# A change to a kernel

A Trainium2 kernel in raw Bass. Each change is traced through the code before it is run; then its result is given, and at the end why.

## The inputs

From the reference program:

~~~python
D_MODEL = 1024
BATCH = 1
SEQ = 256
DEPTH = 2
N_MIXERS = 2
HEAD_DIM = 64
N_HEADS = D_MODEL // HEAD_DIM
ATTN_WIDTH = N_HEADS * HEAD_DIM
ROPE_THETA = 10000.0
NORM_EPS = 1e-6
NSA_KV_HEADS = 2
NSA_GROUP = N_HEADS // NSA_KV_HEADS
NSA_KV_WIDTH = NSA_KV_HEADS * HEAD_DIM
NSA_BRANCHES = 3
CMP_LEN = 32
CMP_STRIDE = 16
CMP_HIDDEN = 256
SLC_LEN = 64
SLC_TOP = 16
WIN_LEN = 512
NSA_IN = ATTN_WIDTH + 6 * NSA_KV_WIDTH + ATTN_WIDTH + NSA_BRANCHES * N_HEADS
SLC_Q_BLOCK = 32
WIN_Q_BLOCK = 128
DIL_PATTERNS = ((128, 1), (512, 4), (2048, 16))
DIL_GROUP_HEADS = (N_HEADS - 2 * (N_HEADS // 3), N_HEADS // 3, N_HEADS // 3)
DIL_IN = 4 * ATTN_WIDTH
DIL_Q_BLOCK = 32
DEPTH_2 = 1
CONV_A_WIDTH = 512
CONV_A_K = 3
DN_HEADS = 8
DN_DK = 128
DN_DV = 128
DN_CONV_K = 5
CHUNK = 64
DN_QK = DN_HEADS * DN_DK
DN_VW = DN_HEADS * DN_DV
N_BRANCH = 2
D_FF = 2816
N_MOD = 9
EPS = 1e-6
IN_COLS = sum(SPLIT_SIZES)
SPLIT_OFFSETS = tuple(int(v) for v in np.cumsum(SPLIT_SIZES)[:-1])
def setup_inputs(seed=0):
    out = dict(first_inputs(seed))
    for name, value in second_inputs(seed + 1).items():
        if name != "x":
            out[name + "_2"] = value
    return out
def setup_inputs(seed=0):
    import zlib
    import numpy as np
    out = dict(_drawn_inputs(seed))
    spreads = {}
    factors = {'norm_g': 3.882,
     'ada_b': 3.415,
     'nsa_pe_k': 8.0,
     'nsa_pe_v': 7.076,
     'nsa_ck_w1': 3.04,
     'nsa_ck_w2': 2.987,
     'norm_ffn1_2': 5.51,
     'norm_mix_2': 2.919,
     'a_log_fwd_2': 2.958,
     'dn_norm_2': 63.535,
     'norm_ffn2_2': 21.918,
     'norm_final_2': 8.697}
    for name, (base, spread) in spreads.items():
        noise = np.random.default_rng([zlib.crc32(name.encode()), seed]).standard_normal(out[name].shape)
        drawn = base * np.exp(spread * noise) if base else spread * noise
        out[name] = jnp.asarray(drawn.astype(out[name].dtype))
    for name, factor in factors.items():
        out[name] = (out[name] * factor).astype(out[name].dtype)
    return out
~~~

## The kernel

This version passes the check below. Parts that the changes do not touch are left out, as marked.

~~~python
from contextlib import ExitStack
import numpy as np
import concourse.bass as bass
from concourse import mybir
P = 128
T = 256
TT = T // P
D = 1024
KC = D // P
NH, DH = 16, 64
G, HG = 2, 8
SCALE = DH ** -0.5
# ... lines 13 to 27 left out
CHUNKS = 2
UNIT = 512 * CHUNKS
RING = 6
# ... lines 31 to 33 left out
SUMS = 4
# ... lines 35 to 39 left out
NORMED = (("dil", 0), ("ffn1_up", 0), ("qkv", 0), ("ffn2_up", 0))
BESIDE = (("nsa", 5), ("dil", 6), ("dil", 7))
Z_OUT = {"nsa": (4, 5), "dil": (6, 7)}
# ... lines 43 to 45 left out
CMP_ADA = (4, 4, 4)
DIL_MASK = ((0, 6, "window"), (6, 11, 4), (11, 16, 16))
N_LEVELS = 6
HALF = P // 2
LINE = 512
def constants():
# ... lines 52 to 80 left out
    row, col = p[:, None] % HALF, np.arange(HALF)[None, :]
    add("ident_half", row == col)
    for lv in range(N_LEVELS):
        s = 1 << lv
        add(f"level_{lv}", (row // (2 * s) == col // (2 * s)) & (row // s != col // s))
# ... lines 86 to 92 left out
    add("four_rows", (p[:, None] % 32) == np.arange(G * NCMP)[None, :])
    return np.ascontiguousarray(np.concatenate(parts, 1)), where
# ... lines 95 to 110 stand in the diff
        self.count = {"split": 0, "pe": 0, "ada": 0}
        self.outputs = {}
# ... lines 113 to 119 stand in the diff
            first = len(self.units)
            consumer = {"ada": "ada", "pe": "pe", "gemm": "split", "ada_mix": None, "beside": None,
                        "beside_more": None}[kind]
            for i, dmas in enumerate(lots):
                if kind == "ada_mix":
                    consumer = "pe" if key[i] in ADA_ON_PE else "ada"
# ... lines 126 to 136 stand in the diff
                self.count[consumer] += 1
            units = list(range(first, len(self.units)))
            if kind == "ada":
                for u in units:
                    self.ada_at[u] = key[1]
            if kind == "ada_mix":
                for n in range(4):
                    self.outputs["ada", n] = (None, [u for u, m in zip(units, key) if m == n])
                self.ada_at.update((u, n) for u, n in zip(units, key) if n not in ADA_ON_PE)
            elif kind in ("beside", "beside_more"):
                for name in dict.fromkeys(key):
                    mine = [u for u, m in zip(units, key) if m == name]
# ... lines 149 to 160 left out
        for stage, j, units in ((*key, units) for key, (_, units) in self.outputs.items()):
# ... lines 162 to 166 left out
        for u, (_, consumer, _) in enumerate(self.units):
# ... lines 168 to 173 left out
        if key in BESIDE:
# ... lines 175 to 185 left out
def column_units(w, width_cols, kc_total, kc=CHUNKS):
    lots = []
    for k0 in range(0, kc_total, kc):
        kn = min(kc, kc_total - k0)
        dmas, at = [], 0
        for ap, c0, cn in w:
            dmas.append((ap[k0 * P:(k0 + kn) * P, c0:c0 + cn].rearrange("(k p) n -> p k n", p=P), kn, width_cols, at, cn))
# ... lines 193 to 199 stand in the diff
Z_AT = 3 * CONV_A + QKV
BA_AT = Z_AT + DN_HEADS * DN_D
GATE_W = 416
def first_stages(A):
    both = {0: ("dve", "act"), 1: ("dve", "act")}
    dve, act = {0: ("dve",), 1: ("dve",)}, {0: ("act",), 1: ("act",)}
    gated = {0: ("gated",), 1: ("gated",)}
    ada0, ada1 = A["ada_w"][0], A["ada_w"][1]
    w, o, ck, cv = A["nsa_w_in"][0], A["nsa_w_out"][0], A["nsa_ck_w1"][0], A["nsa_cv_w1"][0]
    dw, do = A["dil_w_in"][0], A["dil_w_out"][0]
    a2 = A["w_ada_2"][0]
    def ada(n):
        src = (ada0, ada1, a2)[min(n // 6, 2)]
        c = 512 * (n - 6 * min(n // 6, 2))
        return ("ada", ("ada", n), column_units([(src, c, 512)], 512, KC), None)
    def gemm(stage, j, ap, c, n, freers, kc=KC):
        return ("gemm", (stage, j), column_units([(ap, c, n)], n, kc), freers)
    order = (0, 0, 3, 0, 0, 1, 3, 1, 1, 1, 3, 2, 2, 3, 2, 2)
    lots = {n: iter(ada(n)[2]) for n in range(4)}
    s = [("ada_mix", order, [next(lots[n]) for n in order], None)]
    kw_gates = ("gemm", ("nsa", 3), column_units([(w, 1536, 256), (w, 2816, 48)], 304, KC), both)
    def beside(outputs, adas, lead):
        big = [(key, dmas) for key, ap, c in outputs for dmas in column_units([(ap, c, 512)], 512, KC)]
        small = [(("ada", n), dmas) for n in adas for dmas in ada(n)[2]]
        order = []
        for i, unit in enumerate(big):
            order += [unit] + small[lead * i:lead * (i + 1)]
        return ("beside", [key for key, _ in order], [dmas for _, dmas in order], act)
# ... lines 228 to 243 stand in the diff
    def mixed(keys, freers):
        (stage, j), *small = keys
        units = column_units([(dw, 512 * j, 512)], 512, KC)
        return ("beside", [(stage, j)] * len(units) + [("ada", n) for n in small],
                units + [next(lots[n]) for n in small], freers)
    behind = ((), (10, 10), (10, 10), (11, 11), (11, 11, 12, 12), (12, 12, 13, 13, 13, 13))
    parts = [mixed([("dil", j), *behind[j]], dve if j < 4 else act) for j in range(6)]
    s.append(("beside_more", [key for part in parts for key in part[1]], [u for part in parts for u in part[2]],
              {("dil", j): parts[j][3] for j in range(6)}))
    s.append(beside([(("dil", 6 + j), dw, 512 * (6 + j)) for j in range(2)], range(14, 16), 1))
    s += [gemm("dil_out", j, do, 512 * j, 512, gated) for j in range(2)]
    return s, ada, gemm
def second_stages(A, ada, gemm):
# ... lines 257 to 271 left out
    both = {0: ("dve", "act"), 1: ("dve", "act")}
# ... lines 273 to 305 left out
        self.eng, self.sem, self.n = eng, sem, 0
# ... lines 307 to 314 left out
def build(nc, A, const_ap, out, last_block=2):
    ctx = ExitStack()
    with ctx:
        def sb(name, shape, dtype=F32):
            return ctx.enter_context(nc.sbuf_tensor(name, shape, dtype))
        def sem(name):
            return ctx.enter_context(nc.semaphore(name))
        const = sb("const", [P, CONST_TABLE.shape[1]])
# ... lines 323 to 325 left out
        ident, ones = C("ident"), C("ones")
        c_act = sb("c_act", [P, 2 * KC])
        small_ident = sb("small_ident", [2 * KC, 2 * KC])
        mod_shift = sb("mod_shift", [P, 5, KC])
        mod_tmp = sb("mod_tmp", [P, 4])
        direct_sum = sb("direct_sum", [P, 2, 4])
# ... lines 332 to 339 stand in the diff
        lhs_hi = sb("lhs_hi", [P, KC, T], F32R)
        lhs_lo = sb("lhs_lo", [P, KC, T], F32R)
        ring = sb("ring", [P, RING, UNIT])
        x = sb("x", [P, TT, D])
        xn = sb("xn", [P, TT, D])
        ada_acc = sb("ada_acc", [P, SUMS, 512])
        gate_row = sb("gate_row", [P, 2, D])
        y_gated = xn[:, 0, :].rearrange("p (t n) -> p t n", t=2)
        left_tmp = sb("left_tmp", [P, 2, 512])
        row_scale = sb("row_scale", [P, TT, P])
# ... lines 350 to 359 left out
        bank = [ctx.enter_context(nc.psum_tensor(f"bank{i}", [P, 512], F32))[:, :] for i in range(8)]
# ... lines 361 to 377 left out
        landed = [sem(f"landed{i}") for i in range(RING)]
# ... lines 379 to 384 left out
        ada_units = sem("ada_units")
# ... lines 386 to 395 left out
        const_in = sem("const_in")
# ... lines 397 to 403 stand in the diff
        dve_chain = sem("dve_chain")
# ... lines 405 to 420 left out
        plan = Plan(stages)
# ... lines 422 to 435 left out
        stream_end = {"dve": None, "act": None, "pool": None}
        chain = {}
        def await_unit(eng, u):
            eng.wait_ge(landed[u % RING], plan.arrive[u])
        def stream_to(who, last):
            eng = ENG[who]
            if stream_end[who] is not None:
                last = min(last, stream_end[who])
            while streamed[who] <= last:
                u = streamed[who]
                streamed[who] += 1
                dmas, consumer, v = plan.units[u]
                if consumer == "split":
                    n = dmas[0][1] * dmas[0][2]
                    raw, hi, lo = ring[:, u % RING, 0:n], w_hi[:, v % SPLIT, 0:n], w_lo[:, v % SPLIT, 0:n]
                    if who == "act":
                        await_unit(eng, u)
                        if v >= SPLIT:
                            eng.wait_ge(hi_used, v - SPLIT + 1)
                            e, ordinal = plan.rest_of[plan.split_units[v - SPLIT]]
                            eng.wait_ge(lo_ready[e], ordinal + 1)
                        eng.copy(hi, raw).then_inc(hi_ready, 1)
                    elif who == plan.rest_of[u][0]:
                        eng.wait_ge(hi_ready, v + 1)
                        if v >= SPLIT:
                            eng.wait_ge(parts_used, v - SPLIT + 1)
                        eng.tensor_tensor(lo, raw, hi.bitcast(F32), ALU.subtract).then_inc(lo_ready[who], 1)
                elif consumer == "ada" and who == "dve":
                    n = plan.ada_at[u]
                    part = plan.outputs["ada", n][1].index(u)
                    if part == 0 and n >= SUMS:
                        ada_collect_up_to(COLLECTED_BEFORE.get(n, n))
                    for kk in range(CHUNKS * part, CHUNKS * (part + 1)):
                        ada_step(n, kk)
# ... lines 470 to 473 left out
        def gemm(pe, stage, j, left, ready, n, kc_total=KC):
            for _ in gemm_steps(pe, stage, j, left, ready, n, kc_total):
                pass
        def gemm_steps(pe, stage, j, left, ready, n, kc_total=KC, by_tile=0, hi_first=False):
# ... lines 478 to 579 left out
        def ada_step(n, kk):
            dve, link = nc.vector, chain["dve"]
            u = plan.outputs["ada", n][1][kk // CHUNKS]
            acc = ada_acc[:, n % SUMS, :]
            if kk == 0:
                earlier = [a for a in range(n % SUMS, n, SUMS) if a not in ADA_ON_PE]
                if earlier:
                    dve.wait_ge(ada_summed, summed_count(earlier[-1]))
            k = kk % CHUNKS
            if k == 0:
                await_unit(dve, u)
# ... lines 591 to 599 stand in the diff
                    dve.wait_ge(ada_units, plan.units[u][2])
                else:
                    link.wait()
                ins = dve.scalar_tensor_tensor(acc, w, s, acc, ALU.mult, ALU.add)
            if k < CHUNKS - 1:
                link.mark(ins)
            else:
                ins.then_inc(ada_units, 1)
        def ada_beside(n, kk):
            ada_step(n, kk)
            if kk % CHUNKS == CHUNKS - 1:
                u = plan.outputs["ada", n][1][kk // CHUNKS]
                assert all(plan.units[v][1] != "ada" and plan.rest_of.get(v, "-")[0] != "dve"
                           for v in range(streamed["dve"], u))
                streamed["dve"] = u + 1
# ... lines 615 to 618 left out
        def ada_sum(pe, n):
            _, units = plan.outputs["ada", n]
# ... lines 621 to 627 stand in the diff
                for c in range(4):
# ... lines 629 to 635 stand in the diff
            for i, u in enumerate(plan.outputs["ada", n][1]):
                if not first <= i < last:
                    continue
                await_unit(pe, u)
                for c in range(4):
                    for k in range(CHUNKS):
                        kk = CHUNKS * i + k
                        at = k * 512 + c * P
# ... lines 644 to 649 stand in the diff
            n, i, c = 8 + d // 16, d % 16 // 4, d % 4
            u = plan.outputs["ada", n][1][i]
            if c == 0:
                await_unit(pe, u)
            for k in range(CHUNKS):
                kk, at = CHUNKS * i + k, k * 512 + c * P
                mm = pe.matmul(direct_columns(c % 2)[:, n - 8, c // 2, i:i + 1], ring[:, u % RING, at:at + P],
                               c_act[:, kk:kk + 1], start=(k == 0), stop=(k == CHUNKS - 1))
# ... lines 658 to 664 left out
        def ada_collect_up_to(n):
            while collected[0] < n:
                ada_collect(ADA_ORDER[collected[0]])
        def ada_collect(n):
# ... lines 669 to 676 left out
            elif n in ADA_ON_PE:
                dve.wait_ge(pe_units, plan.units[plan.outputs["ada", n][1][-1]][2] + 1)
                dve.wait_ge(mod_ready, n)
# ... lines 680 to 686 left out
            if part < 2:
                dve.tensor_tensor(mod_shift[:, layer, half], sums, bias, ALU.add).then_inc(mod_ready, 1)
            elif part < 4:
                gain = cols[:, 0, 16 + 8 * layer + half.start:16 + 8 * layer + half.stop]
                if n in TOGETHER:
                    dve.wait_ge(mod_ready, ready_count(n) - 1)
                link(dve.tensor_tensor(mod_tmp[:, :], sums, bias, ALU.add))
                dve.scalar_tensor_tensor(mod_scale[:, layer, half], mod_tmp[:, :], 1.0, gain,
                                         ALU.add, ALU.mult).then_inc(mod_ready, 1)
            else:
                row = gate_row[:, layer % 2, 512 * (part % 2):512 * (part % 2) + 512]
                half_ffn = 0.5 if layer in (2, 4) else 1.0
                dve.tensor_scalar(row, bank[6][:, :], half_ffn, None, ALU.mult).then_inc(mod_ready, 1)
# ... lines 700 to 721 left out
        def norm0_left_dve(dve):
            dve.wait_ge(mod_ready, 4)
            for b in range(6):
                if b < 4:
                    await_turn(dve, "norm0", b)
                    if b >= 2:
                        dve.wait_ge(left_lo, LEFT_AT["norm0", b - 2] + 1)
# ... lines 729 to 736 left out
        def norm0_left_act(act):
            for b in range(4):
                act.wait_ge(turn_read["dve"], turn_count("norm0", b))
                left_round(act, left_tmp[:, b % 2, :], lhs_pair(b)[0])
        RESIDUALS = ("nsa_out", "dil_out", "ffn1_down", "mix_out", "ffn2_down")
        A_HALF, B_HALF = slice(0, 512), slice(512, D)
        def stat_at(layer, field, tt, gained=False):
            return stat[:, 6 if gained else layer + 1, field, tt:tt + 1]
        def residual_half_dve(dve, layer):
            stage = RESIDUALS[layer]
            for tt in range(TT):
# ... lines 748 to 750 left out
                dve.wait_ge(mod_ready, ready_count(6 * layer + 4))
# ... lines 752 to 766 left out
        def residual_tile_dve(dve, layer, tt):
# ... lines 768 to 770 left out
            dve.wait_ge(mod_ready, ready_count(6 * layer + 5))
# ... lines 772 to 782 left out
        def square(act, layer, tt, half, gained=False):
# ... lines 784 to 843 left out
        def shift_left_act(act, layer, tt, h):
            name, b = f"norm{layer + 1}", 2 * tt + h
            act.wait_ge(mod_ready, ready_count(6 * layer + 9))
# ... lines 847 to 862 left out
        def norm_dve(dve, layer, link):
            last, first = plan.outputs[RESIDUALS[layer], 1][1], plan.outputs[NORMED[layer]][1]
# ... lines 865 to 876 left out
        def norm_act(act, layer):
            last, first = plan.outputs[RESIDUALS[layer], 1][1], plan.outputs[NORMED[layer]][1]
# ... lines 879 to 898 left out
        def into_norm(pe, layer, left, ready, kc_total=KC):
            last = gemm_steps(pe, RESIDUALS[layer], 1, left, ready, 512, kc_total, by_tile=4)
            first = gemm_steps(pe, *NORMED[layer], from_lhs, f"norm{layer + 1}", 512, by_tile=4, hi_first=True)
# ... lines 902 to 904 left out
            if layer == 1:
                pe.wait_ge(mod_ready, 16)
# ... lines 907 to 937 left out
        def from_lhs(k, tt):
            return lhs_hi[:, k, tt * P:(tt + 1) * P], lhs_lo[:, k, tt * P:(tt + 1) * P]
        nsa = Space()
# ... lines 941 to 1111 left out
        hidden_act, hidden_spread = sem("hidden_act"), sem("hidden_spread")
# ... lines 1113 to 1121 left out
        def rope_parts(dve, key, src, heads):
# ... lines 1123 to 1125 left out
            for tt in range(TT):
                await_output(dve, *key, tt)
# ... lines 1128 to 1152 left out
        def nsa_dve(dve, link):
# ... lines 1154 to 1179 left out
            for kv, (d, pe0) in enumerate(((kc_next, 56), (vc_next, 72))):
                for g in range(G):
                    src = d[:, g, 0:CMP_STRIDE * (NCMP + 1)].rearrange("p (n s) -> p s n", s=CMP_STRIDE)
                    for h in range(2):
                        o = blocks[:, kv, 8 * h:8 * h + 8, g, :]
                        pos = cols[:, 0, pe0 + 8 * h:pe0 + 8 * h + 8].rearrange("p (j o) -> p j o", o=1)
                        ins = dve.tensor_tensor(o, src[:, 0:CMP_STRIDE:2, h:h + NCMP],
                                                pos.broadcast_to([P, 8, NCMP]), ALU.add)
                ins.then_inc(blocks_ready, 1)
            rope_parts(dve, ("nsa", 0), lambda tt: gemm_bank("nsa", 0, tt)[:, :], 8)
# ... lines 1190 to 1202 stand in the diff
            for c in range(2):
                src = hidT[:, 1, c, :].rearrange("p (g n) -> p g n", g=G)
                for g in range(G):
# ... lines 1206 to 1211 stand in the diff
                dve.tensor_copy(k_pair[rows_of, :, odd * NCMP:(odd + 1) * NCMP],
                                bank[6][rows_of, 256:256 + G * NCMP].rearrange("p (g n) -> p g n", g=G))
            for g in range(G):
                n = HG * NCMP
                ins = dve.tensor_tensor(v_blocks[0:n, g, :, :],
                                        bank[7][0:n, 256 + g * DH:256 + (g + 1) * DH].rearrange(
                                            "p (o d) -> p o d", o=1).broadcast_to([n, HG, DH]),
                                        C("head_block")[0:n, :].rearrange("p (h o) -> p h o", o=1).broadcast_to([n, HG, DH]),
# ... lines 1220 to 1238 left out
            some_ada(CMP_ADA[1])
# ... lines 1240 to 1245 left out
            if turn_reader("pc") == "dve":
                n = HG * NCMP
# ... lines 1248 to 1253 stand in the diff
                dve.tensor_tensor(nsa_o[:, tt, HG * g:HG * g + HG, :],
# ... lines 1255 to 1261 stand in the diff
                gt = gates.rearrange("p t (h b) -> p t h b", b=3)[:, :, HG * g + h:HG * g + h + HP, branch]
                link(dve.tensor_tensor(nsa_att.weight[:, grp, :, :], nsa_att.rden[:, grp, :, :], gt, ALU.mult))
# ... lines 1264 to 1267 left out
                dve.tensor_tensor(o_part[:, grp % 2, :, :, :], nsa_att.results(grp),
                                  weight.broadcast_to([P, TT, HP, DH]), ALU.mult).then_inc(nsa_att.pv_read, 1)
# ... lines 1270 to 1275 left out
            def first_half():
                dve.wait_ge(o_added, 4)
# ... lines 1278 to 1284 stand in the diff
            dve.wait_ge(nsa_att.pv_read, last + 1)
            link(dve.tensor_tensor(o, o, o_part[:, last % 2, :, :, :], ALU.add))
# ... lines 1287 to 1294 left out
            ada_collect_up_to(10)
        def await_rotation(act, j, tt):
            act.wait_ge(bank_free["dve", tt], plan.free_count("dve", tt, plan.outputs["nsa", j][0]))
        def nsa_act(act):
# ... lines 1299 to 1315 left out
            def hidden_parts(kv):
                act.wait_ge(pe_units, plan.units[plan.outputs["cmp", kv][1][-1]][2] + 1)
                act.copy(hid_parts[:, kv, :], bank[6 + kv][:, 0:CMP_HIDDEN]).then_inc(hid_copied, 1)
            def hidden_rows(kv):
                act.wait_ge(hid_turned, kv + 1)
# ... lines 1321 to 1327 stand in the diff
                    act.copy(q_plain[:, tt, 8 * j:8 * j + 8, :], gemm_bank("nsa", j, tt).rearrange(
                        "p (h d) -> p h d", d=DH)).then_inc(bank_free["act", tt], 1)
# ... lines 1330 to 1334 left out
            stream_end["act"] = None
            hidden_parts(1)
# ... lines 1337 to 1342 stand in the diff
            act.activation(p_cmp, s_cmp, ACT.Exp, scale=SCALE).then_inc(cmp_exp, 1)
# ... lines 1344 to 1371 left out
        def silu_z(act, stage, z):
            first = (stage, Z_OUT[stage][0])
            for tt in range(TT):
                act.wait_ge(bank_free["act", tt], plan.free_count("act", tt, plan.outputs[first][0]))
# ... lines 1376 to 1407 left out
        def by_halves(pe, stage, name, ready, src, products, vectors, columns_read=0):
# ... lines 1409 to 1420 left out
            for n in vectors:
                for _ in range(8):
                    next(steps)
                ada_sum(pe, n)
            for _ in steps:
                pass
        def nsa_pe(pe):
            def project(j, n=512):
                gemm(pe, "nsa", j, from_lhs, "norm0", n)
            def turn_keys(name, src):
                turn(pe, name, 0, [(src[:, tt, g, :, :].rearrange("p a d -> p (a d)"), P, P, g * T + tt * P)
# ... lines 1432 to 1438 stand in the diff
                        at = (2 * CHUNKS * u + k) * G * NCMP
                        mm = pe.matmul(bank[6 + kv][32 * k:32 * k + 32, 0:CMP_HIDDEN], block_rows[:, kv, at:at + 32],
                                       ring[:, unit % RING, k * CMP_HIDDEN:(k + 1) * CMP_HIDDEN], start=(u == 0), stop=(u == 3))
                    mm.then_inc(pe_units, 1)
            def hidden_rows(kv):
                pe.wait_ge(hid_copied, kv + 1)
                for c in range(2):
                    mm = pe.matmul(bank[6 + kv][:, HID_AT + c * G * NCMP:HID_AT + (c + 1) * G * NCMP],
                                   hid_parts[:, kv, c * P:(c + 1) * P], C("four_rows"), start=True, stop=True)
                mm.then_inc(hid_turned, 1)
            def some(steps, n):
                for _ in range(n):
                    next(steps)
# ... lines 1452 to 1457 left out
            steps = gemm_steps(pe, "nsa", 0, from_lhs, "norm0", 512)
            some(steps, 24)
            turn_keys("kc", kc2)
            turn_keys("vc", vc2)
            some(steps, 24)
            hidden_parts(0)
            steps = gemm_steps(pe, "nsa", 1, from_lhs, "norm0", 512)
            some(steps, 12)
            hidden_rows(0)
            pe.wait_ge(rope_done, 2)
# ... lines 1468 to 1478 stand in the diff
                pe.wait_ge(bank_free["act", tt], plan.free_count("act", tt, o1))
            def plain_rows(tt, c):
                return q_plain[:, tt, 2 * c:2 * c + 2, :].rearrange("p h d -> p (h d)")
# ... lines 1482 to 1488 stand in the diff
                pe.matmul(bank[6][:, 256:256 + n], w2k[:, c, :, :].rearrange("p a d -> p (a d)"), hidT[:, 0, c, :],
# ... lines 1490 to 1501 left out
            for tt in range(TT):
                for c in range(KC):
                    at = (tt * KC + c) * 2 * NCMP
# ... lines 1505 to 1515 stand in the diff
                if i >= 2:
                    pe.wait_ge(cmp_pv_read, i - 1)
                pe.matmul(bank[6 + i % 2][:, :], p_cmpT[0:HG * NCMP, tt, g, :],
# ... lines 1519 to 1525 stand in the diff
            await_banks(pe, "nsa", 4)
            pe.wait_ge(cmp_pv_read, 4)
# ... lines 1528 to 1534 stand in the diff
        dil_z = dil.take(TT, D)
# ... lines 1536 to 1540 left out
        def dil_mask(h):
            kind = [m for a, b, m in DIL_MASK if a <= h < b][0]
            return C(f"mask_{kind}")
# ... lines 1544 to 1548 left out
        def dil_dve(dve, link):
# ... lines 1550 to 1557 left out
            def weigh(grp):
# ... lines 1559 to 1561 left out
                dve.tensor_tensor(dil_o[:, :, HP * grp:HP * (grp + 1), :], dil_att.results(grp),
                                  weight.broadcast_to([P, TT, HP, DH]), ALU.mult).then_inc(dil_att.pv_read, 1)
# ... lines 1564 to 1628 left out
        def dil_pe(pe):
# ... lines 1630 to 1641 left out
            pe.wait_ge(mod_ready, 12)
            await_banks(pe, "dil", 4)
            await_banks(pe, "dil", 5)
            products = beside_products(pe, "dil", (6, 7), "norm1", 12)
# ... lines 1646 to 1989 left out
        def mix_pool(pool):
# ... lines 1991 to 1998 left out
            pool.tensor_tensor(k_len.rearrange("p t h -> p (t h)"), qk_sum[:, 1, :, :].rearrange("p t h -> p (t h)"),
                               C("half").broadcast_to([P, n]), ALU.pow).then_inc(k_len_ready, 1)
            pool.wait_ge(k_len_ready, 2)
            pool.tensor_tensor(qs, qs, C("minus_half").broadcast_to([P, n]), ALU.pow).then_inc(k_len_ready, 1)
# ... lines 2003 to 2017 left out
        def mix_pe(pe):
# ... lines 2019 to 2035 left out
            pe.wait_ge(mod_ready, 24)
# ... lines 2037 to 2169 left out
        def delta_pe(pe):
# ... lines 2171 to 2175 left out
            for r in range(ROUNDS):
                for n, a in ORDER:
# ... lines 2178 to 2184 left out
                    mm.then_inc(d["rows"], 1)
                for n, a in ORDER:
# ... lines 2187 to 2199 left out
                    mm.then_inc(d["products"], 1)
                pe.wait_ge(d["decay"], at_head(r, 0, 0))
                fill(pe, lanes[0].bank[3], 5)
                for n, L in enumerate(lanes):
                    pe.wait_ge(d["first"], at_lane(r, n))
                    in_halves(pe, L.bank[0], L.Y, lambda half, m: ident[half, half]).then_inc(d["first_turned"], 1)
# ... lines 2206 to 2285 left out
        def delta_dve(dve, link):
# ... lines 2287 to 2289 left out
            for r in range(ROUNDS):
# ... lines 2291 to 2293 left out
                for n, a in ORDER:
                    L = lanes[n]
                    dve.wait_ge(d["rows"], at_head(r, n, a))
# ... lines 2297 to 2302 left out
                def system(n, a):
                    L, h = lanes[n], head(r, n, a)
                    kk = L.bank[0]
                    dve.wait_ge(d["decay"], at_head(r, n, a))
                    dve.wait_ge(d["products"], at_head(r, n, a))
# ... lines 2308 to 2329 left out
                for n, L in enumerate(lanes):
                    dve.wait_ge(d["level"], masked_level(r, n, 0))
                    dve.tensor_tensor(L.Y, C("ident_half").rearrange("p (o i) -> p o i", o=1).broadcast_to([P, 8, HALF]),
                                      L.level[:, 0, :, :], ALU.subtract).then_inc(d["first"], 1)
                ada_steps(0)
                for s in range(1, LV + 1):
                    if s > 1:
                        ada_steps(s - 1)
                    for n, L in enumerate(lanes):
# ... lines 2339 to 2343 left out
                        if s == 1:
                            dve.wait_ge(d["first"], at_lane(r, n))
# ... lines 2346 to 2439 left out
        def delta_pool(pool):
            for r in range(ROUNDS):
                for s in range(LV + 1):
                    for n, L in enumerate(lanes):
                        if s == 0:
                            pool.wait_ge(d["blocks"], at_lane(r, n))
                        if s == 2:
                            pool.wait_ge(d["first"], at_lane(r, n))
# ... lines 2448 to 2465 left out
        def second_act(act):
            ffn_act(act, "ffn1")
            norm_act(act, 2)
            for i, name in enumerate(("a_log_fwd_2", "a_log_bwd_2", "dt_bias_fwd_2", "dt_bias_bwd_2")):
                act.dma_start(head_row[:, 8 * i:8 * i + 8], A[name][0].partition_broadcast(P)).then_inc(rows_in, 16)
            act.dma_start(dn_gain, A["dn_norm_2"][0].partition_broadcast(P)).then_inc(rows_in, 16)
# ... lines 2472 to 2474 left out
            act.dma_start(last_gain, A["norm_final_2"].partition_broadcast(P)).then_inc(gain_in, 16)
# ... lines 2476 to 2515 left out
        def _(sp):
            for u, (dmas, consumer, _) in enumerate(plan.units):
                if u == FIRST_UNITS:
                    sp.wait_ge(c_in, 48)
                if u >= RING:
                    _, who, ordinal = plan.units[u - RING]
                    if who == "split":
                        engine, ordinal = plan.rest_of[u - RING]
# ... lines 2524 to 2539 stand in the diff
            for tt in range(TT):
                for e in ("dve", "act"):
                    sp.wait_ge(out_done[e], tt + 1)
                sp.dma_start(out[0, tt * P:(tt + 1) * P, :], result[:, tt, :]).then_inc(stored, 16)
            sp.wait_ge(stored, 16 * TT)
        @block.scalar
        def _(act):
            at = 0
            for i, (ap, n) in enumerate(param_rows(A)):
                if i == 2:
                    a, b = CONST_AT["ident"][0], CONST_AT["ident"][0] + 2 * KC
                    act.dma_start(small_ident[:, :], const_ap[0:2 * KC, a:b]).then_inc(c_in, 16)
                    act.dma_start(x[:, :, :], A["x"][0].rearrange("(t p) d -> p t d", p=P)).then_inc(x_in, 16)
# ... lines 2553 to 2556 left out
                act.dma_start(rows[at:at + n, 0, :], ap).then_inc(c_in if i < 2 else params_in, 16)
                at += n
            act.dma_start(rows[0:120, 1, :], A["conv_dn_2"][0].rearrange("k (r c) -> (k r) c", c=P)).then_inc(params_in, 16)
            act.dma_start(rows[0:24, 2, :], A["ada_b"][0].rearrange("(r c) -> r c", c=P)).then_inc(params_in, 16)
            act.dma_start(rows[24:48, 2, :], A["ada_b"][1].rearrange("(r c) -> r c", c=P)).then_inc(params_in, 16)
            act.dma_start(rows[48:120, 2, :], A["b_ada_2"][0].rearrange("(r c) -> r c", c=P)).then_inc(params_in, 16)
            norm0_act(act)
            act.dma_start(const[:, FIRST_CONST:], const_ap[:, FIRST_CONST:]).then_inc(const_in, 16)
            for twice in range(2):
                act.dma_start(w2k[:, :, twice, :], A["nsa_ck_w2"][0].rearrange("(c p) d -> p c d", p=P)).then_inc(w2_in, 16)
            act.dma_start(w2v, A["nsa_cv_w2"][0].rearrange("(c p) d -> p c d", p=P)).then_inc(w2_in, 16)
# ... lines 2568 to 2572 left out
            act.dma_start(first_gain, A["final_g"].partition_broadcast(P)).then_inc(gain_in, 16)
            norm_act(act, 1)
            second_act(act)
        @block.gpsimd
# ... lines 2577 to 2584 stand in the diff
        @block.vector
        def _(dve):
            link = chain["dve"] = Chain(dve, dve_chain)
            dve.wait_ge(c_ready, 1)
            stream_to("dve", plan.outputs["ada", 0][1][1])
            norm0_dve(dve, link)
            stream_to("dve", plan.outputs["ada", 0][1][-1])
            dve.wait_ge(cols_done, 1)
# ... lines 2593 to 2607 left out
        def _(pe):
            pe.wait_ge(c_in, 48)
            pe.transpose(bank[7][:, 0:2 * KC], rows[0:2 * KC, 0, :], small_ident[:, :]).then_inc(c_turned, 1)
# ... lines 2611 to 2613 left out
            pe.wait_ge(params_in, 16 * (len(param_rows(A)) + 2))
            pe.transpose(bank[7][:, 0:100], rows[0:100, 0, :], ident[0:100, 0:100])
            pe.transpose(bank[7][:, P:P + 120], rows[0:120, 1, :], ident[0:120, 0:120])
            pe.transpose(bank[7][:, 2 * P:2 * P + 120], rows[0:120, 2, :], ident[0:120, 0:120]).then_inc(cols_done, 1)
# ... lines 2618 to 2663 left out
~~~

## The check

Each version is built for the chip and then run in the instruction-level simulator with its race detector on. The run must end, and the outputs must be finite and agree with the reference within bounds. A version can fail by a data race, a semaphore race, a deadlock, NaN or inf, wrong values, a read of memory that it has not written, or a refusal by the build. The simulator fills memory that was never written with NaN and refuses most reads of bytes that still belong to an earlier tile.

## Change 1, to the kernel above

~~~diff
--- before.py
+++ after.py
@@ -95,16 +95,11 @@
 CONST_TABLE, CONST_AT = constants()
 FIRST_CONST = 2 * P + 2
 ADA_ON_PE = (3, 8, 9)
-ADA_ORDER = (0, 1, 2, 3, 4, 6, 7, 8, 9, 5, *range(10, 30))
+ADA_ORDER = tuple(range(30))
 def ready_count(n):
     return ADA_ORDER.index(n) + 1
 def summed_count(n):
     return sum(a not in ADA_ON_PE for a in ADA_ORDER[:ready_count(n)])
-def is_gate(n):
-    return n % 6 >= 4
-def ada_source(A, n):
-    layer = min(n // 6, 2)
-    return layer, 512 * (n - 6 * layer)
 class Plan:
     def __init__(self, stages):
         self.units = []
@@ -113,7 +108,6 @@
         self.freers = []
         self.pair, self.prev, last, self.next_pair = [], [], {}, 1
         self.ada_at = {}
-        self.gate_at = {}
         self.slot_total = [0] * RING
         self.arrive = []
         for kind, key, lots, freers in stages:
@@ -126,11 +120,6 @@
                 elif kind in ("beside", "beside_more"):
                     consumer = "split" if key[i][0] != "ada" else "pe" if key[i][1] in ADA_ON_PE else "ada"
                 slot = len(self.units) % RING
-                if consumer == "ada":
-                    n = key[i][1] if kind in ("beside", "beside_more") else key[i] if kind == "ada_mix" else key[1]
-                    if is_gate(n) and n not in self.gate_at.values():
-                        self.gate_at[len(self.units)] = n
-                        self.slot_total[slot] += 16
                 self.slot_total[slot] += 16 * len(dmas)
                 self.arrive.append(self.slot_total[slot])
                 self.units.append((dmas, consumer, self.count[consumer]))
@@ -193,7 +182,7 @@
             at += cn
         lots.append(dmas)
     return lots
-ARENA = 21264
+ARENA = 21392
 UP_AT = 2048
 LAST_BLOCK = 2
 QKV = 3 * DN_HEADS * DN_D
@@ -228,16 +217,16 @@
     first_cmp, second_cmp = [("pe", ("cmp", i), column_units([(c, 0, 256)], 256, 16, 2 * CHUNKS), None)
                              for i, c in enumerate((ck, cv))]
     s += [gemm("nsa", 2, w, 1024, 512, both), ada(4), kw_gates]
-    s += [gemm("nsa", 0, w, 0, 512, both), first_cmp]
+    s += [gemm("nsa", 0, w, 0, 512, both), ada(5), first_cmp]
     s += [gemm("nsa", 1, w, 512, 512, both), second_cmp]
     s += [gemm("nsa", 4, w, 1792, 512, act), ada(6), ada(7)]
     big = column_units([(w, 2304, 512)], 512, KC)
-    lots = {n: iter(ada(n)[2]) for n in (5, 8, 9)}
-    small = (8, 8, 8, 8, 5, 9, 9, 5, 5, 9, 9, 5)
+    lots = {n: iter(ada(n)[2]) for n in (8, 9)}
+    small = (8, 8, 8, 8, 9, 9, 9, 9)
     order, units = [], []
     for i, unit in enumerate(big):
-        order += [("nsa", 5)] + [("ada", n) for n in small[3 * i:3 * i + 3]]
-        units += [unit] + [next(lots[n]) for n in small[3 * i:3 * i + 3]]
+        order += [("nsa", 5)] + [("ada", n) for n in small[2 * i:2 * i + 2]]
+        units += [unit] + [next(lots[n]) for n in small[2 * i:2 * i + 2]]
     s.append(("beside", order, units, act))
     s += [gemm("nsa_out", j, o, 512 * j, 512, gated) for j in range(2)]
     lots = {n: iter(ada(n)[2]) for n in range(10, 14)}
@@ -332,8 +321,7 @@
         mod_scale = sb("mod_scale", [P, 5, KC])
         stat = sb("stat", [P, 7, 3, TT])
         one_column = sb("one_column", [P, 31])
-        rows = sb("rows", [P, 4, P])
-        gate_bias = rows.rearrange("p r c -> p (r c)")
+        rows = sb("rows", [P, 3, P])
         cols = sb("cols", [P, 3, P])
         sb("to_line", [P, -(-nc.sbuf_base // LINE) * LINE // 4 - nc.sbuf_base // 4])
         assert nc.sbuf_base % LINE == 0
@@ -397,7 +385,6 @@
         cols_done = sem("cols_done")
         cols_ready = sem("cols_ready")
         c_ready = sem("c_ready")
-        bias_cleared = sem("bias_cleared")
         ada_summed = sem("ada_summed")
         mod_ready = sem("mod_ready")
         direct_read = sem("direct_read")
@@ -591,9 +578,7 @@
             w = ring[:, u % RING, k * 512:(k + 1) * 512]
             c = (0 if n < 12 else KC) + kk
             s = c_act[:, c:c + 1]
-            if kk == 0 and is_gate(n):
-                ins = dve.scalar_tensor_tensor(acc, w, s, gate_bias, ALU.mult, ALU.add)
-            elif kk == 0:
+            if kk == 0:
                 ins = dve.tensor_scalar(acc, w, s, None, ALU.mult)
             else:
                 if k == 0:
@@ -621,7 +606,7 @@
             pe.wait_ge(ada_units, plan.units[units[-1]][2] + 1)
             if n >= SUMS:
                 first = TOGETHER[n][0] if n in TOGETHER else n
-                pe.wait_ge(mod_ready, ready_count(4) if n == 5 else ready_count(first) - 1)
+                pe.wait_ge(mod_ready, ready_count(first) - 1)
             acc = ada_acc[:, n % SUMS, :]
             sums = sum_columns(n)
             if n % 6 < 4:
@@ -629,7 +614,12 @@
                     mm = pe.matmul(sums[:, c:c + 1], acc[:, c * P:(c + 1) * P], ones[:, 0:1],
                                    start=True, stop=True)
             else:
-                mm = pe.matmul(bank[6][:, :], ones, acc, start=True, stop=True)
+                for c in range(4):
+                    r = 4 * n + c
+                    mm = pe.matmul(bank[6][:, c * P:(c + 1) * P], ones, acc[:, c * P:(c + 1) * P],
+                                   start=True, stop=False)
+                    mm = pe.matmul(bank[6][:, c * P:(c + 1) * P], bias_pick(r), rows[0:120, 2, :],
+                                   start=False, stop=True)
             mm.then_inc(ada_summed, 1)
         def ada_direct(pe, n, first, last):
             acc = bank[n][:, 0:16]
@@ -644,6 +634,8 @@
                         mm = pe.matmul(acc[:, 4 * i + c:4 * i + c + 1], ring[:, u % RING, at:at + P],
                                        c_act[:, kk:kk + 1], start=(k == 0), stop=(k == CHUNKS - 1))
                 mm.then_inc(pe_units, 1)
+        def bias_pick(r):
+            return ident[0:120, r:r + 1].broadcast_to([120, P])
         def direct_columns(parity):
             return bank[2 + parity][:, 3 * P:3 * P + 16].rearrange("p (n i c) -> p n c i", n=2, c=2)
         def ada_direct_product(pe, d):
@@ -1190,13 +1182,14 @@
             stream_to("dve", plan.outputs["nsa", 1][1][2])
             read_turns("dve", "ks", lambda b: ksT.rearrange("p g t -> p (g t)"), [0])
             stream_to("dve", plan.outputs["nsa", 1][1][3])
-            stream_end["dve"] = plan.outputs["nsa", 4][1][1]
+            ada_collect_up_to(6)
+            stream_end["dve"] = plan.outputs["nsa", 1][1][-1]
             rope_parts(dve, ("nsa", 1), lambda tt: gemm_bank("nsa", 1, tt)[:, :], 8)
             stream_end["dve"] = None
             ada_done = [0]
             def some_ada(n):
                 for _ in range(n):
-                    ada_beside((6, 7, 5)[ada_done[0] // 8], ada_done[0] % 8)
+                    ada_beside((6, 7)[ada_done[0] // 8], ada_done[0] % 8)
                     ada_done[0] += 1
             read_turns("dve", "qp", lambda b: qpT[:, 2 * b:2 * b + 2, :].rearrange("p c t -> p (c t)"), range(2))
             dve.wait_ge(hidden_act, 2)
@@ -1206,6 +1199,7 @@
                     ins = dve.tensor_copy(hid_rep[:, c, g, :, :], src[:, g:g + 1, :].broadcast_to([P, HG, NCMP]))
             ins.then_inc(hidden_spread, 1)
             read_turns("dve", "qp", lambda b: qpT[:, 2 * b:2 * b + 2, :].rearrange("p c t -> p (c t)"), range(2, 4))
+            stream_to("dve", plan.outputs["nsa", 4][1][1])
             dve.wait_ge(cmp_kv_done, 1)
             for odd in range(2):
                 rows_of = slice(DH * odd, DH * odd + DH)
@@ -1248,6 +1242,7 @@
                 await_turn(dve, "pc")
                 dve.tensor_copy(p_cmpT.rearrange("p t g q -> p (t g q)")[0:n, :],
                                 turn_bank("pc")[0:n, :]).then_inc(turn_read["dve"], 1)
+            some_ada(CMP_ADA[2])
             for i in range(4):
                 tt, g = i // 2, i % 2
                 dve.wait_ge(cmp_pv_done, i + 1)
@@ -1255,7 +1250,6 @@
                                   bank[6 + i % 2].rearrange("p (h d) -> p h d", d=DH),
                                   w_cmp[:, tt, HG * g:HG * g + HG].rearrange("p (h o) -> p h o", o=1).broadcast_to([P, HG, DH]),
                                   ALU.mult).then_inc(cmp_pv_read, 1)
-            some_ada(CMP_ADA[2])
             def weigh(grp):
                 g, branch, h = grp // 4, 1 + grp // 2 % 2, HP * (grp % 2)
                 nsa_att.reciprocal(dve, grp, link)
@@ -1278,7 +1272,7 @@
                 gated(0)
             n_before = ada_done[0]
             def ada_in_attention(i):
-                some_ada(n_before + (24 - n_before) * (i + 1) // 32 - ada_done[0])
+                some_ada(n_before + (16 - n_before) * (i + 1) // 32 - ada_done[0])
             nsa_att.dve(dve, link, weigh, ada_in_attention, lambda: None, first_half)
             last = nsa_att.groups - 1
             o = nsa_o[:, :, NH - HP:NH, :]
@@ -1321,7 +1315,7 @@
                 act.activation(hidT[:, kv, :, :].rearrange("p c n -> p (c n)"),
                                bank[6 + kv][:, HID_AT:HID_AT + 2 * G * NCMP], ACT.Silu).then_inc(hidden_act, 1)
             for j in range(2):
-                stream_end["act"] = (plan.outputs["nsa", 1][1][-1], plan.outputs["nsa", 4][1][1])[j]
+                stream_end["act"] = plan.outputs["nsa", 1][1][-1]
                 for tt in range(TT):
                     await_output(act, "nsa", j, tt)
                     await_rotation(act, j, tt)
@@ -1337,6 +1331,7 @@
             read_turns("act", "qp", lambda b: qpT[:, 2 * b:2 * b + 2, :].rearrange("p c t -> p (c t)"), range(2))
             hidden_rows(1)
             read_turns("act", "qp", lambda b: qpT[:, 2 * b:2 * b + 2, :].rearrange("p c t -> p (c t)"), range(2, 4))
+            stream_to("act", plan.outputs["nsa", 4][1][1])
             read_turns("act", "qr", lambda b: qrT[:, 2 * b:2 * b + 2, :].rearrange("p c t -> p (c t)"), range(4))
             stream_to("act", plan.outputs["nsa", 4][1][3])
             act.wait_ge(cmp_shifted, 1)
@@ -1432,7 +1427,7 @@
                                    for g in range(G) for tt in range(TT)])
             def hidden_parts(kv):
                 pe.wait_ge(blocks_ready, kv + 1)
-                pe.wait_ge(mod_ready, ready_count(4))
+                pe.wait_ge(mod_ready, 5 + kv)
                 for u, unit in enumerate(plan.outputs["cmp", kv][1]):
                     await_unit(pe, unit)
                     for k in range(2 * CHUNKS):
@@ -1468,11 +1463,12 @@
             turn_keys("ks", ks2)
             pe.wait_ge(rope_done, 4)
             turn_keys("kw", kw2)
+            some(steps, 24)
+            pe.wait_ge(hidden_act, 1)
+            ada_sum(pe, 5)
             for _ in steps:
                 pass
             hidden_parts(1)
-            steps = gemm_steps(pe, "nsa", 4, from_lhs, "norm0", 512)
-            some(steps, 12)
             n = G * NCMP
             o1 = plan.outputs["nsa", 1][0]
             for tt in range(TT):
@@ -1482,7 +1478,6 @@
             turn_tokens(pe, "qp", plain_rows, range(2))
             hidden_rows(1)
             turn_tokens(pe, "qp", plain_rows, range(2, 4))
-            some(steps, 12)
             pe.wait_ge(hidden_act, 2)
             pe.wait_ge(w2_in, 48)
             for c in range(2):
@@ -1505,11 +1500,12 @@
                     mm = pe.matmul(bank[6][:, at:at + 2 * NCMP], qpT[:, c, tt * P:(tt + 1) * P], k_pair[:, c // 4, :],
                                    start=True, stop=True)
             mm.then_inc(cmp_scored, 1)
-            some(steps, 12)
+            steps = gemm_steps(pe, "nsa", 4, from_lhs, "norm0", 512)
+            some(steps, 24)
             pe.wait_ge(cmp_exp, 1)
             turn(pe, "pc", 0, [(p_cmp[:, tt, HG * g:HG * g + HG, :].rearrange("p h n -> p (h n)"), P, HG * NCMP,
                                 (2 * tt + g) * P) for tt in range(TT) for g in range(G)])
-            some(steps, 4)
+            some(steps, 8)
             await_turns_read(pe, "pc", [0])
             for i in range(4):
                 tt, g = i // 2, i % 2
@@ -1519,7 +1515,7 @@
                           v_blocks[0:HG * NCMP, g, :, :].rearrange("p h d -> p (h d)"),
                           start=True, stop=True).then_inc(cmp_pv_done, 1)
                 if i % 2:
-                    some(steps, 4)
+                    some(steps, 8)
             await_turns_read(pe, "qr", range(4))
             await_banks(pe, "nsa", 0)
             await_banks(pe, "nsa", 1)
@@ -1528,7 +1524,7 @@
             products = beside_products(pe, "nsa", (5,), "norm0", 0)
             nsa_att.pe(pe, products, 48 - BEHIND, lead=1, before_turn=lambda j: ada_direct_product(pe, j))
             by_halves(pe, "nsa_out", "nsa_o", 0, lambda tt, c: nsa_o[:, tt, 2 * c:2 * c + 2, :].rearrange("p h d -> p (h d)"),
-                      products, (6, 7, 5), 2)
+                      products, (6, 7), 2)
             into_norm(pe, 0, from_lhs, "nsa_o")
         dil = Space(nsa_rope_end)
         dil_q, dil_k, dil_v = [dil.take(TT, NH, DH) for _ in range(3)]
@@ -2524,16 +2520,6 @@
                         sp.wait_ge(lo_ready[engine], ordinal + 1)
                     else:
                         sp.wait_ge({"pe": pe_units, "ada": ada_units}[who], ordinal + 1)
-                if u in plan.gate_at:
-                    n = plan.gate_at[u]
-                    layer, c = ada_source(A, n)
-                    earlier = [v for v in plan.gate_at if v < u]
-                    if earlier:
-                        sp.wait_ge(ada_units, plan.units[earlier[-1]][2] + 1)
-                    else:
-                        sp.wait_ge(bias_cleared, 1)
-                    row = (A["ada_b"][0], A["ada_b"][1], A["b_ada_2"][0])[layer].rearrange("(o c) -> o c", o=1)
-                    sp.dma_start(gate_bias[0:1, :], row[:, c:c + 512]).then_inc(landed[u % RING], 16)
                 for src, kn, width, at, cn in dmas:
                     dst = ring[:, u % RING, 0:kn * width].rearrange("p (k n) -> p k n", k=kn)[:, :, at:at + cn]
                     sp.dma_start(dst, src).then_inc(landed[u % RING], 16)
@@ -2577,8 +2563,6 @@
         def _(pool):
             pool.wait_ge(first_const_in, 16)
             norm0_pool(pool)
-            pool.wait_ge(cols_done, 1)
-            pool.memset(gate_bias, 0.0).then_inc(bias_cleared, 1)
             nsa_pool(pool)
             dil_pool(pool)
             second_pool(pool)
~~~

### Trace

1. Hunks in order.
- `ADA_ORDER` becomes `range(30)`; `is_gate` and `ada_source` go.
- `Plan` loses `gate_at` and its extra 16 on `slot_total`.
- `ARENA` goes from 21264 to 21392.
- Stages: `ada(5)` moves between `("nsa", 0)` and `first_cmp`. The `("nsa", 5)` beside stage holds only 8 and 9, two small units per big one.
- `rows` shrinks to `[P, 3, P]`; `gate_bias` and `bias_cleared` go.
- `ada_step` starts every sum with `tensor_scalar`.
- `ada_sum` waits `ready_count(first) - 1` and adds the gate bias in bank 6 by matmul through `bias_pick`.
- DVE: `ada_collect_up_to(6)`, stream bounds, `some_ada` over `(6, 7)`, `some_ada(CMP_ADA[2])` earlier, 16 in place of 24 in `ada_in_attention`.
- ACT: stream bounds.
- PE: `hidden_parts` waits `5 + kv`; `ada_sum(pe, 5)` sits inside `("nsa", 1)`; the `("nsa", 4)` steps are regrouped; `by_halves` takes `(6, 7)`.
- SP loses the bias DMA; Pool loses the memset.

2. Space. `rows` loses 128 words, 512 bytes, exactly one `LINE`, so the padding of `to_line` is unchanged. If `ARENA` is in words, it takes those 128 back. The sum is level.

3. Bias matmul. `r = 4 * n + c`. For n = 4, r is 16..19 in the rows of `ada_b[0]`. For n = 10, r is 40..43, in `rows[24:48]`. For n = 29, r ends at 119, the last row of `rows[48:120]`. PE waits `params_in` before its transposes, so rows 0..119 are written. `bias_pick(r)` is an [120, 128] selector, and its product with `rows[0:120, 2, :]` is row r on all 128 partitions. Shapes and values agree.

4. Could the start of quarter c+1 spoil quarter c? The Trainium skill (PSUM page) says `first_mm` clears the bits of the whole bank, not the data. Each quarter finishes its pair before the next starts, and PE writes land in issue order. This is closed by the loop order.

5. Counts. PE now sums 0, 1, 2, 4, 5, 6, 7. `summed_count(5)` = 5, and 5 is the fifth. `ready_count(5)` = 6. `ada_step(5)` reuses slot 1, whose earlier user is 1. The constants 12, 16 and 24 on `mod_ready` are unaffected, since the two orders agree from 10 on. `slot_total` and the DMAs of SP lose the same 16, so `landed` stays consistent.

6. Bank 6 around sum 5. PE waits `hidden_act` >= 1 before `ada_sum(pe, 5)`, so the hidden rows of kv 0 are read. `hidden_parts(1)` waits `mod_ready` >= 6, which is the read of bank 6 by `ada_collect(5)`. The DVE collect comes after streaming `("nsa", 1)` unit 3, while PE needs 12 + 24 = 36 steps, units 0 to 2. The ACT call `hidden_rows(0)`, which raises `hidden_act` to 1, is left out.

7. Steps of `("nsa", 4)`: 24 + 8 + 8 + 8 = 48. Before: 12 + 12 + 12 + 4 + 4 + 4 = 48. The count holds.

8. Ring order now. Number the stages from `("nsa", 4)`: units 0..3, `ada 6` 4..7, `ada 7` 8..11, then the beside stage. With `small = (8, 8, 8, 8, 9, 9, 9, 9)`: 12 big0, 13 and 14 are 8[0], 8[1], 15 big1, 16 and 17 are 8[2], 8[3], 18 big2, and so on. SP issues in this order, and unit u waits for u - 6, as `RING = 6`. So 16 waits for 10 = `ada 7` unit 2, and 17 waits for 11 = `ada 7` unit 3. Both are freed by `ada_units`, which DVE raises after every second `ada_beside`.

9. When does DVE free them? `CMP_ADA = (4, 4, 4)`. With one use of each entry, 12 steps are done before attention: all 8 of `ada 6` and 4 of `ada 7`, so `n_before = 12`. The first use is in a left-out line. In attention, the target after call i is `12 + 4 * (i + 1) // 32`. At i = 0 it is 12, at i = 7 it is 13, at i = 15 it is 14, at i = 31 it is 16. Unit 10 is complete at 14, so i = 15. Unit 11 is complete at 16, so i = 31, the last call.

10. When does PE need them? `before_turn` runs `ada_direct_product(pe, j)`, with `n = 8 + d // 16`, `i = d % 16 // 4` and `c = d % 4`. At `c == 0` it runs `await_unit(pe, u)`. d = 0 awaits unit 13, d = 4 unit 14, d = 8 unit 16, d = 12 unit 17. So before turn 8 PE waits for unit 16, which SP holds until DVE call 15. Before turn 12 it waits for unit 17, held until call 31.

11. Can DVE reach call 15 while PE stands before turn 8? The body of `nsa_att.dve` is left out. What is printed: both sides count 32 items (d covers 2 x 16, the DVE fraction is over 32), `lead=1` on PE, and `weigh` depends on results made by PE. DVE would have to run seven items past the PE turns, and at turn 12 nineteen items.

12. The same arithmetic on the version before, as a test. The old small order gives 12 big0, 13..15 8[0..2], 16 big1, 17 8[3]. d = 8 awaits unit 15, which needs unit 9, already freed at 12 steps. d = 12 awaits unit 17, which needs unit 11 at 16 steps: `12 + 12 * (i + 1) // 32` reaches 16 at i = 10, before turn 12. Unit 16 needs unit 10 at 14 steps, i = 5. Its `("nsa", 5)` product falls near turn 12. All hold, so the model fits the passing version and only the new pacing breaks it.

13. The rest. Big units are freed by the splitting engines, and `ada 9` units come later, so neither relieves the wait: SP is in order behind units 16 and 17. The moved `some_ada(CMP_ADA[2])` only changes when the twelfth step is done.

14. Weighing. Bias, counts, space and bank 6 close. The new pacing of `ada 7` spreads four steps over 32 calls, while the ring puts the direct units 8[2] and 8[3] six places behind it. PE waits on `landed`, SP on `ada_units`, DVE on PE. The forecast is a deadlock in the NSA attention. The remaining doubt is in the left-out attention body and in any further `some_ada` call.

Verdict before the run: it deadlocks (chance of passing: 32 in 100).

### Result

The version deadlocked.

~~~text
DeadlockException: Deadlock detected!
simulate(): machine quiescent with 45 timeline(s) still parked — deadlock:
  core 0 I-1200: parked on SemWait { wait: SyncWait { sync_type: semaphore, id: 162, ant_name: Some("nsa_att_probs_turned"), wait_mode: sem_ge_imm, wait_value: Some(9), wait_reg: None }, receive_overhead_ns: 8 }
  core 0 I-185: parked on SemWait { wait: SyncWait { sync_type: semaphore, id: 114, ant_name: Some("ada_units"), wait_mode: sem_ge_imm, wait_value: Some(27), wait_reg: None }, receive_overhead_ns: 0 }
  core 0 I-3254: parked on SemWait { wait: SyncWait { sync_type: semaphore, id: 166, ant_name: Some("nsa_att_pv_read"), wait_mode: sem_ge_imm, wait_value: Some(2), wait_reg: None }, receive_overhead_ns: 35 }
  core 0 I-3874: parked on SemWait { wait: SyncWait { sync_type: semaphore, id: 162, ant_name: Some("nsa_att_probs_turned"), wait_mode: sem_ge_imm, wait_value: Some(10), wait_reg: None }, receive_overhead_ns: 11 }
  core 0 I-7282: parked on SemWait { wait: SyncWait { sync_type: semaphore, id: 104, ant_name: Some("landed4"), wait_mode: sem_ge_imm, wait_value: Some(176), wait_reg: None }, receive_overhead_ns: 29 }
[cut]
~~~

## Trying a fix

Steps 8 to 11 found this fault. `ada_units` at 27 is SP holding direct unit 16 until `ada 7` unit 2, the fourteenth step, is read; `landed4` at 176 is PE's `await_unit` before turn 8; `probs_turned` at 9 waits behind it. The repair must restore the earlier pace.

~~~diff
--- before.py
+++ after.py
@@ -1273,5 +1273,5 @@
             n_before = ada_done[0]
             def ada_in_attention(i):
-                some_ada(n_before + (16 - n_before) * (i + 1) // 32 - ada_done[0])
+                some_ada(min(16, n_before + (24 - n_before) * (i + 1) // 32) - ada_done[0])
             nsa_att.dve(dve, link, weigh, ada_in_attention, lambda: None, first_half)
             last = nsa_att.groups - 1
~~~

With `n_before` at 12, likely as in step 9, DVE reaches 14 steps at call 5 and 16 at call 10, as in the passing version. Unit 16 then lands for turn 8 and unit 17 for turn 12, where the old order needed the same call 10. The `min` stops at the 16 steps of `(6, 7)`. The risk is a fault after attention that the deadlock hid, such as bank 6 or the later gate sums. Chance of passing: 80 in 100.

The patched version passed the check.

The run confirms that this pace ends the deadlock and that nothing behind it fails; no chip ran it. The patch cures the fault and adds no wait. It gives up the even spread: calls 11 to 31 run no step. "The repair must restore the earlier pace" is too strong: the direct units need only 14 steps before turn 8 and 16 before turn 12. Where the `("nsa", 5)` products fall, which may ask for a step sooner, is left out. `n_before` = 12 rests partly on a left-out line. That DVE reaches call 5 before turn 8 and call 10 before turn 12 rests on the left-out attention body; the passing run bears out only that the pace is enough.

## Why change 1 failed

The deciding rule comes from the code: SP fills the ring in one in-order stream, and a unit goes out only when the unit `RING = 6` places before it is free. The pace of whoever frees that unit is therefore part of the order. Before the change, the formula aimed at 24 steps in all, so with `n_before` = 12 the 32 calls shared 12 steps, and the `ada 7` units were freed early as a side effect. With 16 in the formula that protection went. These are real semaphore waits, so a chip would hang too (not run).

The trace in hindsight. The forecast was right. Steps 8 to 10 decided it, and they hold. Step 9 took one use of each `CMP_ADA` entry, one of them in a line left out; the parked values fit its 12 steps. Step 11 rested on the left-out attention body and left open whether DVE can reach call 15 while PE stands before turn 8; the result settles that it does not. Step 12's placing of the `("nsa", 5)` product near turn 12 was also a guess. Step 2's reading of `ARENA` was conditional; the run got past the build. The closings of steps 3 to 6 are supported by the patched version, which keeps those lines and passes.

To carry over. When units are reordered in a ring that one in-order queue fills, take each unit the consumer awaits and every unit queued ahead of it, step back by the ring depth, and check that the earlier unit can be freed without anything the consumer does only after that wait, since total counts alone do not show it.
